# A change to a kernel

A Trainium2 kernel in Tile. Each change is traced through the code before it is run; then its result is given, and at the end why.

## The inputs

From the reference program:

~~~python
D_MODEL = 1024
BATCH = 1
SEQ = 256
DEPTH = 2
HEAD_DIM = 64
ATTN_Q_HEADS = 8
ATTN_KV_HEADS = 2
WINDOW = 128
SGU_GROUPS = 4
SGU_GROUP_DIM = 64
SGU_CHUNK = 128
GLA_HEADS = 4
GLA_KEY_DIM = 64
GLA_VALUE_DIM = 64
GLA_GATE_RANK = 16
GLA_TAU = 16.0
GLA_CHUNK = 64
D_FF = 2816
RMS_EPS = 1e-6
NEG_INF = -1e30
ATTN_Q_W = ATTN_Q_HEADS * HEAD_DIM
ATTN_KV_W = ATTN_KV_HEADS * HEAD_DIM
SGU_W = SGU_GROUPS * SGU_GROUP_DIM
GLA_QK_W = GLA_HEADS * GLA_KEY_DIM
GLA_V_W = GLA_HEADS * GLA_VALUE_DIM
MIX_W = ATTN_Q_W + SGU_W + GLA_V_W
IN_SPLITS = (ATTN_Q_W, ATTN_KV_W, ATTN_KV_W, SGU_W, SGU_W,
             GLA_QK_W, GLA_QK_W, GLA_V_W, GLA_V_W, GLA_GATE_RANK)
IN_W = ATTN_Q_W + 2 * ATTN_KV_W + 2 * SGU_W + 2 * GLA_QK_W + 2 * GLA_V_W + GLA_GATE_RANK
kernel_name = "hymba_style_swa_sgu_gla_macaron"
_drawn_inputs = setup_inputs
def setup_inputs(seed: int = 0) -> dict:
    key = jax.random.key(seed)
    ks = jax.random.split(key, 24)
    f32 = jnp.float32
    def nrm(k, shape, scale):
        return jax.random.normal(k, shape, f32) * scale
    def gain(k, shape):
        return 1.0 + 0.02 * jax.random.normal(k, shape, f32)
    L, D, F = DEPTH, D_MODEL, D_FF
    return {
        "x": nrm(ks[0], (BATCH, SEQ, D), 1.0),
        "ffn1_norm": gain(ks[1], (L, D)),
        "ffn1_w_gate": nrm(ks[2], (L, D, F), D ** -0.5),
        "ffn1_w_up": nrm(ks[3], (L, D, F), D ** -0.5),
        "ffn1_w_down": nrm(ks[4], (L, F, D), F ** -0.5),
        "mix_norm": gain(ks[5], (L, D)),
        "w_in": nrm(ks[6], (L, D, IN_W), D ** -0.5),
        "attn_q_norm": gain(ks[7], (L, HEAD_DIM)),
        "attn_k_norm": gain(ks[8], (L, HEAD_DIM)),
        "attn_sinks": nrm(ks[9], (L, ATTN_Q_HEADS), 1.0),
        "sgu_v_norm": gain(ks[10], (L, SGU_W)),
        "sgu_w": nrm(ks[11], (L, SGU_GROUPS, SGU_CHUNK, SGU_CHUNK), SGU_CHUNK ** -0.5),
        "sgu_b": 1.0 + 0.1 * jax.random.normal(ks[12], (L, SGU_GROUPS, SGU_CHUNK), f32),
        "gla_w_gate_up": nrm(ks[13], (L, GLA_GATE_RANK, GLA_QK_W), GLA_GATE_RANK ** -0.5),
        "gla_b_gate": nrm(ks[14], (L, GLA_QK_W), 0.1),
        "gla_out_norm": gain(ks[15], (L, GLA_VALUE_DIM)),
        "w_out": nrm(ks[16], (L, MIX_W, D), MIX_W ** -0.5),
        "ffn2_norm": gain(ks[17], (L, D)),
        "ffn2_w_gate": nrm(ks[18], (L, D, F), D ** -0.5),
        "ffn2_w_up": nrm(ks[19], (L, D, F), D ** -0.5),
        "ffn2_w_down": nrm(ks[20], (L, F, D), F ** -0.5),
    }
def setup_inputs(seed=0):
    import zlib
    import numpy as np
    out = dict(_drawn_inputs(seed))
    spreads = {}
    factors = {'ffn1_norm': 4.033,
     'attn_q_norm': 8.0,
     'attn_k_norm': 8.0,
     'sgu_v_norm': 38.275,
     'gla_b_gate': 3.666,
     'gla_out_norm': 30.55,
     'ffn2_norm': 5.451,
     'attn_sinks': 8.0,
     'sgu_b': 5.538}
    for name, (base, spread) in spreads.items():
        noise = np.random.default_rng([zlib.crc32(name.encode()), seed]).standard_normal(out[name].shape)
        drawn = base * np.exp(spread * noise) if base else spread * noise
        out[name] = __import__('jax').numpy.asarray(drawn.astype(out[name].dtype))
    for name, factor in factors.items():
        out[name] = (out[name] * factor).astype(out[name].dtype)
    return out
~~~

## The kernel

This version passes the check below.

~~~python
from contextlib import ExitStack
import concourse.bass as bass
import concourse.tile as tile
from concourse import mybir
from concourse.masks import make_identity
from concourse._compat import with_exitstack
F32 = mybir.dt.float32
F32R = mybir.dt.float32r
BF16 = mybir.dt.bfloat16
U32 = mybir.dt.uint32
AF = mybir.ActivationFunctionType
ALU = mybir.AluOpType
AX = mybir.AxisListType
ENG = mybir.EngineType
P = 128
D = 1024
KC = D // P
DFF = 2816
FB = 256
NJ = DFF // FB
L = 2
EPS = 1e-6
NEG = -1e30
W_IN = (512, 272, 512, 512, 512)
UW = 1024
RAW_BUFS = 4
HL_BUFS = 10
class Op:
    __slots__ = ("eng", "cost", "call", "deps", "succ", "rank", "bulk", "index", "end", "left", "ready")
    def __init__(self, eng, cost, call, bulk, index):
        self.eng, self.cost, self.call, self.bulk, self.index = eng, cost, call, bulk, index
        self.deps, self.succ, self.rank, self.end, self.ready = set(), [], 0.0, 0.0, 0.0
class Plan:
    LAT = 0.15
    SLACK = 0.5
    DMA_LAT = 2.0
    def __init__(self, nc):
        self.nc = nc
        self.ops = []
        self.hist = {}
        self.psum = set()
        self.last_bulk = None
    def _region(self, ap):
        t = ap.tensor.name
        dims = [tuple(x) for x in ap.ap]
        row, parts = dims[0]
        first, off = divmod(ap.offset, row)
        size = 2 if ap.dtype == BF16 else 4
        pm = 0
        for q in range(first // 32, (first + parts - 1) // 32 + 1):
            pm |= 1 << q
        if t in self.psum:
            return t, pm, 1
        spans = [(off, 1)]
        for step, n in sorted(dims[1:], key=lambda d: d[0]):
            if step == 0 or n == 1:
                continue
            out = []
            for a, w in spans:
                if step <= w:
                    out.append((a, w + step * (n - 1)))
                else:
                    out.extend((a + i * step, w) for i in range(n))
            spans = out
        fm = 0
        for a, w in spans:
            a, b = a * size // 32, ((a + w) * size - 1) // 32
            fm |= ((1 << (b - a + 1)) - 1) << a
        return t, pm, fm
    def add(self, eng, cost, call, writes, reads, bulk=False, after=()):
        op = Op(eng, cost, call, bulk, len(self.ops))
        for ap, w in [(a, True) for a in writes] + [(a, False) for a in reads]:
            t, pm, fm = self._region(ap)
            bank = t in self.psum
            kept = []
            for entry in self.hist.get(t, ()):
                o, p2, f2, w2 = entry
                hit = pm & p2 and fm & f2
                if o is not op and ((hit and (w or w2)) or (bank and o.eng != eng)):
                    op.deps.add(o)
                if not (w and o is not op and hit and p2 & ~pm == 0 and f2 & ~fm == 0):
                    kept.append(entry)
            kept.append((op, pm, fm, w))
            self.hist[t] = kept
        op.deps.update(after)
        if bulk:
            if self.last_bulk is not None:
                op.deps.add(self.last_bulk)
            self.last_bulk = op
        self.ops.append(op)
        return op
    def _space(self, *aps):
        return any(a.tensor.name in self.psum for a in aps)
    def mm(self, out, lhsT, rhs, start=True, stop=True, bulk=False):
        n = rhs.free_size()
        cost = n / 2400.0 + 0.003 if lhsT.dtype == F32R else 4 * n / 2400.0 + 0.005
        return self.add("PE", cost, lambda: self.nc.tensor.matmul(out, lhsT, rhs, start=start, stop=stop),
                        [out], [lhsT, rhs], bulk)
    def turn(self, out, in_, ident):
        return self.add("PE", 0.056 if in_.dtype == F32R else 0.109, lambda: self.nc.tensor.transpose(out=out, in_=in_, identity=ident),
                        [out], [in_, ident])
    def act(self, out, in_, func=AF.Copy, scale=1.0, bias=0.0, accum=None, extra=0.0, after=()):
        cost = ((61 if self._space(in_) else 112) + out.free_size()) / 1200.0 + extra
        reads, writes, kw = [in_], [out], {}
        for name, v in (("scale", scale), ("bias", bias)):
            if not isinstance(v, float):
                reads.append(v)
                cost += 0.093
        if accum is not None:
            writes.append(accum)
            kw["accum_out"] = accum
            cost += 0.093
        if func != AF.Copy:
            kw["bias"] = bias
        if func == AF.Copy and isinstance(scale, float) and scale == 1.0:
            call = lambda: self.nc.scalar.copy(out=out, in_=in_)
        else:
            call = lambda: self.nc.scalar.activation(out=out, in_=in_, func=func, scale=scale, **kw)
        return self.add("ACT", cost, call, writes, reads, after=after)
    def vec(self, name, after=(), **kw):
        aps = {k: v for k, v in kw.items() if hasattr(v, "tensor")}
        writes = [v for k, v in aps.items() if k in ("out", "accum_out")]
        reads = [v for k, v in aps.items() if k not in ("out", "accum_out")]
        n = max(v.free_size() for v in aps.values())
        psum = self._space(*aps.values())
        if name in ("tensor_scalar", "tensor_copy") and not psum:
            n //= 2
        cost = ((62 if psum else 66) + n) / 960.0
        cost += 0.063 * any(k.startswith("scalar") for k in aps)
        return self.add("DVE", cost, lambda: getattr(self.nc.vector, name)(**kw), writes, reads, after=after)
    def power(self, out, in0, in1):
        return self.add("POOL", 0.3 + 0.165 * out.free_size(),
                        lambda: self.nc.gpsimd.tensor_tensor(out=out, in0=in0, in1=in1, op=ALU.pow), [out], [in0, in1])
    def pool(self, cost, call, writes, reads=()):
        return self.add("POOL", cost, call, writes, reads)
    def load(self, out, in_):
        nbytes = out.free_size() * out.partition_size() * 4
        return self.add("DMA", max(0.1, nbytes / 360e3), lambda: self.nc.sync.dma_start(out=out, in_=in_), [out], [])
    def load_small(self, out, in_):
        return self.add("ACT", 0.1, lambda: self.nc.scalar.dma_start(out=out, in_=in_), [out], [])
    def store(self, out, in_, queue):
        eng, dma = (("DMA", self.nc.sync), ("ACT", self.nc.scalar))[queue]
        return self.add(eng, 0.1, lambda: dma.dma_start(out=out, in_=in_), [], [in_])
    def _lat(self, a, b):
        if a.eng == "DMA":
            return self.DMA_LAT + (self.SLACK if b.eng == "PE" else 0.0)
        if a.eng == b.eng:
            return 0.0 if a.eng == "PE" else 0.05
        return self.LAT + (self.SLACK if b.eng == "PE" else 0.0)
    def issue(self):
        for op in self.ops:
            op.left = len(op.deps)
            for d in op.deps:
                d.succ.append(op)
        for op in reversed(self.ops):
            op.rank = op.cost + max((self._lat(op, s) + s.rank for s in op.succ), default=0.0)
        engines = ("PE", "ACT", "DVE", "POOL", "DMA")
        free = dict.fromkeys(engines, 0.0)
        waiting = {e: [] for e in engines}
        for op in self.ops:
            if op.left == 0:
                waiting[op.eng].append(op)
        todo = len(self.ops)
        while todo:
            best = None
            for e in engines:
                if not waiting[e]:
                    continue
                t = max(free[e], min(o.ready for o in waiting[e]))
                if best is None or t < best[0]:
                    best = (t, e)
            t, e = best
            op = max((o for o in waiting[e] if o.ready <= t), key=lambda o: (not o.bulk, o.rank, -o.index))
            waiting[e].remove(op)
            op.call()
            free[e] = op.end = t + op.cost
            todo -= 1
            for s in op.succ:
                s.ready = max(s.ready, op.end + self._lat(op, s))
                s.left -= 1
                if s.left == 0:
                    waiting[s.eng].append(s)
        self.total = max(free.values())
@with_exitstack
def hybrid_trunk(ctx: ExitStack, tc: tile.TileContext, x_in, norms, w_gu1, w_d1, w_in, w_out,
                 w_gu2, w_d2, pcol, prow, sgu_wT, gla_wg, out):
    nc = tc.nc
    pl = Plan(nc)
    sb = ctx.enter_context(tc.tile_pool(name="sb", bufs=1))
    ps = ctx.enter_context(tc.tile_pool(name="ps", bufs=1, space=bass.MemoryType.PSUM))
    def tile_(name, *shape, dtype=F32, rows=P):
        return sb.tile([rows] + list(shape), dtype, tag=name, name=name)
    class Ring:
        def __init__(self, name, n, *shape, dtype=F32):
            self.tiles = [tile_(f"{name}{i}", *shape, dtype=dtype) for i in range(n)]
            self.i = -1
        def __call__(self):
            self.i += 1
            return self.tiles[self.i % len(self.tiles)]
    banks = {}
    for name in ("acc0", "acc1", "acc2", "acc3", "gu0", "gu1", "tr0", "tr1"):
        banks[name] = ps.tile([P, 512], F32, tag=name, name=name)
        pl.psum.add(banks[name].tensor.name)
    turns = {"gu": 0, "tr": 0}
    def bank(kind):
        if kind in turns:
            turns[kind] ^= 1
            return banks[f"{kind}{turns[kind]}"]
        return banks[kind]
    def cut(ap, pattern, **kw):
        return ap.rearrange(pattern, **kw)
    def spread(ap, shape):
        return ap.unsqueeze(len(ap.shape)).broadcast_to(shape)
    ident, ident_r = tile_("ident", P), tile_("ident_r", P, dtype=F32R)
    mhalf = tile_("mhalf", 8)
    amask = tile_("amask", 2, P)
    tri, upp, bdm = tile_("tri", P), tile_("upp", P), tile_("bdm", P)
    gcol = tile_("gcol", 3 * L, KC)
    xt = [tile_(f"x{t}", D) for t in range(2)]
    hT = [[tile_(f"h{t}{i}", KC, P, dtype=F32R) for i in range(2)] for t in range(2)]
    mix_a = [tile_(f"ma{i}", 2, 4, P, dtype=F32R) for i in range(2)]
    mix_b = [cut(hT[1][i], "p (t c) q -> p t c q", t=2) for i in range(2)]
    q_hl = tile_("q_hl", 8, 2, 64, dtype=F32R)
    a_third = [cut(cut(q_hl[:, 4 * i:4 * i + 4], "p h a d -> p (h a d)"), "p (t f q) -> p t f q", t=2, f=2)
               for i in range(2)]
    uv = tile_("uv", 2, 512)
    vn = uv[:, :, 256:512]
    E = [cut(cut(uv, "p t c -> p (t c)"), "p (h k q) -> p h k q", h=8, k=1), tile_("e1", 8, 2, P)]
    flat = cut(E[1], "p h k q -> p (h k q)")
    acts = [flat[:, i * FB:(i + 1) * FB] for i in range(4)]
    gates_ = [flat[:, (4 + i) * FB:(5 + i) * FB] for i in range(2)]
    hg = Ring("hg", 2, 4, P)
    junk = cut(E[0], "p h k q -> p (h k q)").bitcast(BF16)[:, 0:D]
    raws = Ring("raw", RAW_BUFS, UW)
    his, los = Ring("wh", HL_BUFS, UW, dtype=F32R), Ring("wl", HL_BUFS, UW, dtype=F32R)
    rings = {}
    def small(name, n, depth=4):
        if name not in rings:
            rings[name] = Ring(name, depth, n)
        return rings[name]()
    col, row = tile_("col", 6), tile_("row", 328)
    sinks, og, vg = row[:, 0:8], row[:, 8:72], row[:, 72:328]
    wg = tile_("wg", 256, rows=17)
    wsT = tile_("wsT", 4, P)
    kT = [tile_(f"kT{i}", 2, 2, P, dtype=F32R) for i in range(2)]
    kgain = tile_("kgain", 1)
    lrT = tile_("lrT", 2, P, rows=17)
    v_pad = tile_("v_pad", 2, 2, 4, 64)
    kst = tile_("kst", 3, 256)
    attnT = tile_("attnT", 2, 2, 2, P)
    qn_ring = Ring("qn", 1, 8, 64)
    va = [tile_(f"va{t}", P) for t in range(2)]
    lr = [tile_(f"lr{t}", 16) for t in range(2)]
    kn = [tile_(f"kn{t}", 2, 2, 64) for t in range(2)]
    glog = tile_("glog", 2, 256)
    ep, em = tile_("ep", 2, 2, P), tile_("em", 2, 2, P)
    dec = tile_("dec", 2, 2, 2)
    qk = [tile_(f"qk{t}", 512) for t in range(2)]
    cg = tile_("cg", 2, 256)
    S = tile_("S", 3, 2, P)
    t2 = Ring("t2", 3, 512)
    class Unit:
        def __init__(self, src, width):
            self.src, self.width, self.h = src, width, None
        def split(self):
            w = self.width
            raw, self.h, self.l = raws(), his(), los()
            pl.load(raw[:, :w], self.src)
            pl.act(self.h[:, :w], raw[:, :w])
            for a, b in ((0, w // 2), (w // 2, w)):
                pl.vec("tensor_tensor", out=self.l[:, a:b], in0=raw[:, a:b], in1=self.h[:, a:b].bitcast(F32),
                       op=ALU.subtract)
    def units_of(src, width, n):
        return [Unit(src[:, i * width:(i + 1) * width], width) for i in range(n)]
    def ready(units):
        for u in units:
            if u.h is None:
                u.split()
    g = nc.gpsimd
    def select(t, pattern, base, mult, cmp, fill):
        pl.pool(0.3, lambda: g.affine_select(out=t, in_=t, pattern=pattern, base=base, channel_multiplier=mult,
                                             compare_op=cmp, fill=fill), [t], [t])
    def fill(t, v):
        pl.pool(0.1 + t.free_size() / 1100.0, lambda: g.memset(t, v), [t])
    pl.pool(0.5, lambda: make_identity(nc, ident), [ident])
    pl.vec("tensor_copy", out=ident_r, in_=ident)
    fill(mhalf, -0.5)
    pl.load_small(gcol, norms)
    for t in range(2):
        for n in range(2):
            s = slice(n * 512, (n + 1) * 512)
            pl.load(xt[t][:, s], x_in[t * P:(t + 1) * P, s])
    def constants():
        fill(lrT, 1.0)
        for t in (v_pad, kst, attnT, amask, bdm):
            fill(t, 0.0)
        select(amask[:, 0, :], [[1, P]], 0, -1, ALU.is_gt, NEG)
        select(amask[:, 1, :], [[-1, P]], 0, 1, ALU.is_ge, NEG)
        fill(tri, 1.0 / 16.0)
        fill(tri[0:64, 64:128], 0.0)
        select(tri, [[1, P]], 0, -1, ALU.is_ge, 0.0)
        fill(upp, 1.0 / 16.0)
        fill(upp[64:128, 0:64], 0.0)
        select(upp, [[-1, P]], 0, 1, ALU.is_gt, 0.0)
        fill(bdm[0:64, 0:64], 1.0)
        fill(bdm[64:128, 64:128], 1.0)
    rstd = [None, None]
    last_silu = [None]
    def rsqrt_mean(name, n, ssum, scale):
        v = small("v" + name, n)
        pl.vec("tensor_scalar", out=v, in0=ssum, scalar1=scale, scalar2=EPS, op0=ALU.mult, op1=ALU.add)
        r = small("r" + name, n)
        pl.power(r, v, mhalf[:, :n])
        return r
    def split_psum(hi, lo, src):
        pl.act(hi, src)
        pl.vec("tensor_tensor", out=lo, in0=src, in1=hi.bitcast(F32), op=ALU.subtract)
    def mm3(dst, ah, al, wh, wl, start, stop):
        for i, (lhs, rhs) in enumerate(((ah, wh), (ah, wl), (al, wh))):
            pl.mm(dst, lhs, rhs, start=start and i == 0, stop=stop and i == 2, bulk=True)
    def residual(t, acc, scale, step):
        for c in range(0, D, step):
            s = slice(c, c + step)
            pl.vec("scalar_tensor_tensor", out=xt[t][:, s], in0=acc[c // 512][:, c % 512:c % 512 + step],
                   scalar=scale, in1=xt[t][:, s], op0=ALU.mult, op1=ALU.add)
    def norm(t, i):
        hi, lo = hT[t]
        for n in range(2):
            s = slice(4 * n, 4 * n + 4)
            tr = cut(bank("tr"), "p (k q) -> p k q", k=4)
            for k in range(4):
                pl.turn(tr[:, k, :], xt[t][:, (4 * n + k) * P:(4 * n + k + 1) * P], ident)
            h = hg()
            pl.vec("tensor_tensor", out=h, in0=tr, in1=spread(gcol[:, i, s], [P, 4, P]), op=ALU.mult)
            pl.act(hi[:, s, :], h)
            pl.vec("tensor_tensor", out=lo[:, s, :], in0=h, in1=hi[:, s, :].bitcast(F32), op=ALU.subtract)
        ss = small("ss1", 1)
        pl.act(junk, xt[t], AF.Square, accum=ss)
        rstd[t] = rsqrt_mean("n", 1, ss, 1.0 / D)
    def ffn_phase(l, gu, dn):
        acc = [[banks["acc0"], banks["acc1"]], [banks["acc2"], banks["acc3"]]]
        g_units = [units_of(gu[l, j], UW, 4) for j in range(NJ)]
        d_units = [units_of(dn[l, j], UW, 2) for j in range(NJ)]
        act_tiles = {}
        aT = [[cut(mix_a[i][:, s], "p (t f) q -> p t f q", t=2) for i in range(2)] for s in range(2)] + [a_third]
        def gate_up(j, t):
            o = bank("gu")
            hi, lo = hT[t]
            for kc in range(KC):
                u = g_units[j][kc // 2]
                s = slice((kc % 2) * 512, (kc % 2) * 512 + 512)
                mm3(o, hi[:, kc, :], lo[:, kc, :], u.h[:, s], u.l[:, s], kc == 0, kc == KC - 1)
            sg, a = gates_[t], acts[2 * (j % 2) + t]
            pl.act(sg, o[:, 0:FB], AF.Silu, scale=rstd[t], extra=1.283 if j == 0 and t == 0 else 0.0)
            last_silu[0] = pl.ops[-1]
            pl.vec("scalar_tensor_tensor", out=a, in0=o[:, FB:2 * FB], scalar=rstd[t], in1=sg,
                   op0=ALU.mult, op1=ALU.mult)
            act_tiles[j, t] = a
        def turn_act(j):
            tr = cut(bank("tr"), "p (t f q) -> p t f q", t=2, f=2)
            for t in range(2):
                for f in range(2):
                    pl.turn(tr[:, t, f, :], act_tiles[j, t][:, f * P:(f + 1) * P], ident)
            split_psum(aT[j % 3][0], aT[j % 3][1], tr)
        def down(j, t):
            hi, lo = aT[j % 3]
            for f, n in ((0, 0), (1, 0), (0, 1), (1, 1)):
                u = d_units[j][f]
                s = slice(n * 512, (n + 1) * 512)
                mm3(acc[t][n], hi[:, t, f, :], lo[:, t, f, :], u.h[:, s], u.l[:, s],
                    j == 0 and f == 0, j == NJ - 1 and f == 1)
        for j in range(NJ):
            ready(g_units[j])
            gate_up(j, 0)
            if j > 0:
                turn_act(j - 1)
            gate_up(j, 1)
            if j > 0:
                ready(d_units[j - 1])
                down(j - 1, 0)
                if j < NJ - 2:
                    down(j - 1, 1)
                elif j == NJ - 1:
                    down(j - 2, 1)
        turn_act(NJ - 1)
        ready(d_units[NJ - 1])
        def finish_a():
            down(NJ - 1, 0)
            return acc[0]
        def finish_b():
            down(NJ - 2, 1)
            down(NJ - 1, 1)
            return acc[1]
        return finish_a, finish_b, 0.5
    def mix_phase(l):
        pl.load(col, pcol[l])
        pl.load(row, prow[l].partition_broadcast(P))
        pl.vec("tensor_tensor", out=kgain, in0=col[:, 0:1], in1=col[:, 1:2], op=ALU.mult)
        pl.load(wg, gla_wg[l])
        pl.load(wsT, sgu_wT[l])
        select(wsT, [[0, 4], [1, P]], 0, -1, ALU.is_ge, 0.0)
        off, i_units = 0, []
        for n in W_IN:
            us = []
            for s in (2, 2, 2, 2) if n == 512 else (3, 3, 2):
                us.append((Unit(w_in[l, :, off:off + s * n], s * n), s))
                off += s * n
            i_units.append(us)
        o_units = units_of(w_out[l], D, KC)
        def proj(i, t, name):
            n = W_IN[i]
            ready([u for u, _ in i_units[i]])
            o = banks[name]
            hi, lo = hT[t]
            kc = 0
            for u, s in i_units[i]:
                for q in range(s):
                    c = slice(q * n, (q + 1) * n)
                    mm3(o[:, :n], hi[:, kc, :], lo[:, kc, :], u.h[:, c], u.l[:, c], kc == 0, kc == KC - 1)
                    kc += 1
            return o
        def group_rs(src, n, scale=1.0):
            sq = cut(t2()[:, :n * 64], "p (g c) -> p g c", c=64)
            pl.act(sq, src, AF.Square, scale=scale)
            ssum = small(f"ss{n}", n)
            pl.vec("tensor_reduce", out=ssum, in_=sq, axis=AX.X, op=ALU.add)
            return rsqrt_mean(f"g{n}", n, ssum, 1.0 / 64)
        def queries(t, o):
            o = cut(o, "p (h d) -> p h d", d=64)
            r = group_rs(o, 8, rstd[t])
            rr = small("rr8", 8)
            pl.vec("tensor_scalar", out=rr, in0=r, scalar1=rstd[t], scalar2=None, op0=ALU.mult)
            qn = qn_ring()
            pl.vec("tensor_tensor", out=qn, in0=o, in1=spread(rr, [P, 8, 64]), op=ALU.mult)
            pl.act(q_hl[:, :, 0, :], qn)
            pl.vec("tensor_tensor", out=q_hl[:, :, 1, :], in0=qn, in1=q_hl[:, :, 0, :].bitcast(F32), op=ALU.subtract)
            for i in range(2):
                b = bank("tr")
                tr = cut(b.bitcast(F32R), "p (c q) -> p c q", c=4)
                for c in range(4):
                    pl.turn(tr[:, c, :], cut(q_hl[:, 4 * i + c], "p a d -> p (a d)"), ident_r)
                dst, src = mix_a[i][:, t], cut(b, "p (c q) -> p c q", c=4)
                if i == 0:
                    pl.act(dst, src)
                else:
                    pl.vec("tensor_copy", out=dst, in_=src)
        def keys_values(t, o):
            pl.vec("tensor_scalar", out=lr[t], in0=o[:, 256:272], scalar1=rstd[t], scalar2=None, op0=ALU.mult)
            ko = cut(o[:, 0:128], "p (h d) -> p h d", d=64)
            r = group_rs(ko, 2, rstd[t])
            rr = small("rr2", 2)
            pl.vec("tensor_scalar", out=rr, in0=r, scalar1=rstd[t], scalar2=None, op0=ALU.mult)
            pl.vec("tensor_tensor", out=kn[t], in0=ko.unsqueeze(2).broadcast_to([P, 2, 2, 64]),
                   in1=rr.unsqueeze(2).unsqueeze(3).broadcast_to([P, 2, 2, 64]), op=ALU.mult)
            pl.act(va[t], o[:, 128:256], scale=rstd[t])
            tr = cut(bank("tr"), "p (c q) -> p c q", c=4)
            pl.turn(tr[0:16, 2, :], lr[t], ident)
            for g in range(2):
                pl.turn(tr[:, g, :], cut(kn[t][:, g], "p a d -> p (a d)"), ident)
            pl.vec("tensor_copy", out=lrT[0:16, t, :], in_=tr[0:16, 2, :])
            pl.act(kT[0][:, :, t, :], tr[:, 0:2, :], scale=kgain)
            pl.vec("scalar_tensor_tensor", out=kT[1][:, :, t, :], in0=tr[:, 0:2, :], scalar=kgain,
                   in1=kT[0][:, :, t, :].bitcast(F32), op0=ALU.mult, op1=ALU.subtract)
        def decay():
            z = cut(bank("gu"), "p (t c) -> p t c", t=2)
            for t in range(2):
                pl.mm(z[:, t, :], lrT[:, t, :], wg)
            a = cut(t2(), "p (t c) -> p t c", t=2)
            load = pl.add("ACT", 1.283, lambda: nc.scalar.preload_act_table_set("natural_log_exp_and_others"),
                          [], [], after=[last_silu[0]])
            pl.act(a, z, AF.Abs, after=[load])
            pl.act(a, a, AF.Exp, scale=-1.0)
            pl.act(a, a, AF.Ln, bias=1.0)
            pl.vec("scalar_tensor_tensor", out=glog, in0=z, scalar=0.0, in1=a, op0=ALU.min, op1=ALU.subtract)
            bT = cut(bank("gu"), "p (t r c) -> p t r c", t=2, r=2)
            for t in range(2):
                for p in range(2):
                    pl.mm(bT[:, t, p, :], glog[:, t, p * P:(p + 1) * P], tri)
            pl.act(ep, bT, AF.Exp)
            pl.act(em, bT, AF.Exp, scale=-1.0)
            bl = cut(bank("gu"), "p (t c) -> p t c", t=2)
            for t in range(2):
                pl.mm(bl[:, t, :], upp, glog[:, t, :])
            pl.act(kst[0:64, 0:3:2, :], bl[0:64], AF.Exp)
            pl.act(kst[64:128, 1, :], bl[64:128, 0], AF.Exp)
            pl.vec("tensor_copy", out=dec, in_=ep[:, :, :, 63::64])
        def gla_qk(t, o):
            pl.act(qk[t], o, scale=rstd[t])
            tr = cut(bank("tr"), "p (c q) -> p c q", c=4)
            for c in range(4):
                pl.turn(tr[:, c, :], qk[t][:, c * P:(c + 1) * P], ident)
            pl.vec("scalar_tensor_tensor", out=ep[:, t], in0=tr[:, 0:2, :], scalar=0.125, in1=ep[:, t],
                   op0=ALU.mult, op1=ALU.mult)
            pl.vec("tensor_tensor", out=em[:, t], in0=tr[:, 2:4, :], in1=em[:, t], op=ALU.mult)
            for c in range(2 - t):
                s = slice(64 * c, 64 * c + 64)
                n = 2 * t + c
                pl.vec("tensor_tensor", out=kst[s, n, :], in0=qk[t][s, 256:512], in1=kst[s, n, :], op=ALU.mult)
        def gla_scores():
            for par in range(2):
                s = slice(64 * par, 64 * par + 64)
                sc = cut(bank("gu"), "p (c q) -> p c q", c=4)
                for t in range(2):
                    for p in range(2):
                        pl.mm(sc[:, 2 * t + p, :], em[s, t, p, :], ep[s, t, p, :])
                dst = cut(attnT[:, par], "p t r c -> p (t r) c")
                mask = tri.bitcast(U32).unsqueeze(1).broadcast_to([P, 4, P])
                pl.add("DVE", 0.6, lambda dst=dst, mask=mask, sc=sc: nc.vector.copy_predicated(dst, mask, sc),
                       [dst], [mask, sc])
        def gla_vg(t, o):
            pl.act(v_pad[:, t, :, 0:4:3, :], cut(o[:, 0:256], "p (r a e) -> p r a e", r=2, a=2), scale=rstd[t])
            pl.vec("tensor_scalar", out=cg[:, t, :], in0=o[:, 256:512], scalar1=rstd[t], scalar2=None, op0=ALU.mult)
        def gla_state():
            d0 = cut(bank("gu"), "p (c r e) -> p c r e", c=2, r=2)
            for c in range(2):
                for p in range(2):
                    pl.mm(d0[:, c, p, :], kst[:, c, p * P:(p + 1) * P], v_pad[:, 0, p, 0:4:3, :])
            pl.vec("tensor_tensor", out=cut(S[:, 0:2], "p c r e -> p (c r) e"), in0=cut(d0, "p c r e -> p (c r) e"),
                   in1=bdm.unsqueeze(1).broadcast_to([P, 4, P]), op=ALU.mult)
            d1 = cut(bank("gu")[:, 0:256], "p (r e) -> p r e", r=2)
            for p in range(2):
                pl.mm(d1[:, p, :], kst[:, 2, p * P:(p + 1) * P], v_pad[:, 1, p, 0:4:3, :])
            pl.vec("tensor_tensor", out=S[:, 2], in0=d1, in1=bdm.unsqueeze(1).broadcast_to([P, 2, P]), op=ALU.mult)
            for n in (1, 2):
                for p in range(2):
                    pl.vec("scalar_tensor_tensor", out=S[:, n, p, :], in0=S[:, n - 1, p, :],
                           scalar=dec[:, n // 2, p, n % 2:n % 2 + 1], in1=S[:, n, p, :], op0=ALU.mult, op1=ALU.add)
        def gla_out():
            o = cut(bank("gu"), "p (t r e) -> p t r e", t=2, r=2)
            for t in range(2):
                for p in range(2):
                    for par in range(2):
                        if par == 1:
                            for c in range(2):
                                n = 2 * t + c
                                if n > 0:
                                    s = slice(64 * c, 64 * c + 64)
                                    pl.mm(o[s, t, p, :], ep[:, t, p, s], S[:, n - 1, p, :], start=False, stop=False)
                        pl.mm(o[:, t, p, :], attnT[:, par, t, p, :], v_pad[:, t, p, 2 * par:2 * par + 2, :],
                              start=par == 0, stop=par == 1)
            o8 = cut(o, "p t r (a e) -> p (t r a) e", a=2)
            r = group_rs(o8, 8)
            on = qn_ring()
            pl.vec("tensor_tensor", out=on, in0=o8, in1=spread(r, [P, 8, 64]), op=ALU.mult)
            return on
        def out_gate(after):
            th = cut(t2(), "p (t c) -> p t c", t=2)
            pl.act(th, cg, AF.Tanh, scale=0.5, after=after)
            pl.vec("scalar_tensor_tensor", out=cg, in0=th, scalar=1.0, in1=cg, op0=ALU.add, op1=ALU.mult)
            c8 = cut(cg, "p t (h e) -> p (t h) e", e=64)
            pl.vec("scalar_tensor_tensor", out=c8, in0=c8, scalar=0.5,
                   in1=og.unsqueeze(1).broadcast_to([P, 8, 64]), op0=ALU.mult, op1=ALU.mult)
        def gla_turn(on):
            pl.vec("tensor_tensor", out=on, in0=on, in1=cut(cg, "p t (h e) -> p (t h) e", e=64), op=ALU.mult)
            tr = cut(bank("tr"), "p (t r q) -> p t r q", t=2, r=2)
            for t in range(2):
                for p in range(2):
                    pl.turn(tr[:, t, p, :], on[:, 4 * t + 2 * p:4 * t + 2 * p + 2, :], ident)
            split_psum(mix_b[0][:, :, 0:2, :], mix_b[1][:, :, 0:2, :], tr)
        def scores(t):
            km = slice(0, 2) if t else slice(1, 2)
            mx = small("mx", 8, 2)
            for b in range(4):
                sc = cut(bank("gu"), "p (h k q) -> p h k q", h=2, k=2)
                for g in range(2):
                    h = 2 * b + g
                    q = mix_a[h // 4][:, t, h % 4, :]
                    for i in range(2):
                        pl.mm(sc[:, g], q, kT[i][:, g] if t else kT[i][:, :, 0, :], start=i == 0, stop=i == 1)
                for g in range(2):
                    h = 2 * b + g
                    pl.vec("tensor_tensor_reduce", out=E[t][:, h], in0=sc[:, g] if t else sc[:, g, g:g + 1],
                           in1=amask[:, km, :], scale=1.0, scalar=-3.0e38, op0=ALU.add, op1=ALU.max,
                           accum_out=mx[:, h:h + 1])
            return mx
        def softmax(t, mx):
            m, nm, es, sm, ri = (small(x, 8, 2) for x in ("m", "nm", "es", "sm", "ri"))
            pl.vec("scalar_tensor_tensor", out=m, in0=mx, scalar=0.125, in1=sinks, op0=ALU.mult, op1=ALU.max)
            pl.vec("tensor_scalar", out=nm, in0=m, scalar1=-1.0, scalar2=None, op0=ALU.mult)
            pl.vec("tensor_tensor", out=es, in0=sinks, in1=m, op=ALU.subtract)
            pl.act(es, es, AF.Exp)
            for h in range(8):
                pl.act(E[t][:, h], E[t][:, h], AF.Exp, scale=0.125, bias=nm[:, h:h + 1], accum=sm[:, h:h + 1])
            last = pl.ops[-1]
            pl.vec("tensor_tensor", out=sm, in0=sm, in1=es, op=ALU.add)
            pl.vec("reciprocal", out=ri, in_=sm)
            for h in range(8):
                pl.vec("tensor_scalar", out=E[t][:, h], in0=E[t][:, h], scalar1=ri[:, h:h + 1], scalar2=None,
                       op0=ALU.mult)
            return last
        def values(t):
            av = cut(banks["acc3"], "p (c q) -> p c q", c=4)
            kbs = (0, 1) if t else (0,)
            for i in kbs:
                for g in range(2):
                    tr = cut(bank("tr"), "p (c q) -> p c q", c=4)
                    for c in range(4):
                        pl.turn(tr[:, c, :], E[t][:, 2 * c + g, i, :], ident)
                    pT = hg()
                    if g == 0:
                        pl.act(pT, tr)
                    else:
                        pl.vec("tensor_copy", out=pT, in_=tr)
                    pl.mm(av[64 * g:64 * g + 64], va[i][:, 64 * g:64 * g + 64], pT, start=i == 0, stop=i == kbs[-1])
            split_psum(mix_a[0][:, t], mix_a[1][:, t], av)
        def sgu_in(t, o, after):
            pl.act(uv[:, t, :], o, AF.Gelu_apprx_tanh, scale=rstd[t], extra=0.0 if t else 1.283, after=after)
            v4 = cut(vn[:, t, :], "p (g c) -> p g c", c=64)
            r = group_rs(v4, 4)
            pl.vec("tensor_tensor", out=v4, in0=v4, in1=spread(r, [P, 4, 64]), op=ALU.mult)
            pl.vec("tensor_tensor", out=vn[:, t, :], in0=vn[:, t, :], in1=vg, op=ALU.mult)
        def sgu_out():
            s4 = cut(bank("gu"), "p (g t c) -> p g t c", g=4, t=2)
            for g in range(4):
                pl.mm(s4[:, g], wsT[:, g, :], vn[:, :, 64 * g:64 * g + 64])
            y = cut(t2(), "p (t c) -> p t c", t=2)
            for g in range(4):
                c = slice(64 * g, 64 * g + 64)
                pl.vec("scalar_tensor_tensor", out=y[:, :, c], in0=s4[:, g], scalar=col[:, 2 + g:3 + g],
                       in1=uv[:, :, c], op0=ALU.add, op1=ALU.mult)
            tr = cut(bank("tr"), "p (t r q) -> p t r q", t=2, r=2)
            for t in range(2):
                for p in range(2):
                    pl.turn(tr[:, t, p, :], y[:, t, p * P:(p + 1) * P], ident)
            split_psum(mix_b[0][:, :, 2:4, :], mix_b[1][:, :, 2:4, :], tr)
        queries(0, proj(0, 0, "acc0"))
        queries(1, proj(0, 1, "acc1"))
        keys_values(0, proj(1, 0, "acc2"))
        keys_values(1, proj(1, 1, "acc0"))
        decay()
        mx = scores(0)
        softmax(0, mx)
        gla_qk(0, proj(2, 0, "acc3"))
        gla_qk(1, proj(2, 1, "acc1"))
        mx = scores(1)
        gla_scores()
        values(0)
        last_exp = softmax(1, mx)
        gla_vg(0, proj(3, 0, "acc2"))
        gla_vg(1, proj(3, 1, "acc0"))
        gla_state()
        on = gla_out()
        values(1)
        sgu_in(0, proj(4, 0, "acc1"), [last_exp])
        sgu_in(1, proj(4, 1, "acc2"), [last_exp])
        out_gate([last_exp])
        gla_turn(on)
        sgu_out()
        acc = [[banks["acc0"], banks["acc1"]], [banks["acc3"], banks["acc2"]]]
        def out_chunk(c, t):
            ready([o_units[c]])
            m = mix_a if c < 4 else mix_b
            u = o_units[c]
            for n in range(2):
                s = slice(n * 512, (n + 1) * 512)
                mm3(acc[t][n], m[0][:, t, c % 4, :], m[1][:, t, c % 4, :], u.h[:, s], u.l[:, s], c == 0, c == KC - 1)
        for t in range(2):
            for c in range(4):
                out_chunk(c, t)
        for c in range(4, 6):
            out_chunk(c, 0)
        def finish_a():
            for c in range(6, 8):
                out_chunk(c, 0)
            return acc[0]
        def finish_b():
            for c in range(4, 8):
                out_chunk(c, 1)
            return acc[1]
        return finish_a, finish_b, 1.0
    for t in range(2):
        norm(t, 0)
    n_norm = 0
    for l in range(L):
        for kind in range(3):
            if kind == 1:
                fa, fb, sc = mix_phase(l)
            else:
                fa, fb, sc = ffn_phase(l, *((w_gu1, w_d1) if kind == 0 else (w_gu2, w_d2)))
            n_norm += 1
            if n_norm == 1:
                constants()
            for t, f in enumerate((fa, fb)):
                acc = f()
                if n_norm < 3 * L:
                    residual(t, acc, sc, 512)
                    norm(t, n_norm)
                else:
                    residual(t, acc, sc, 256)
                    for n in range(4):
                        s = slice(n * 256, (n + 1) * 256)
                        pl.store(out[t * P:(t + 1) * P, s], xt[t][:, s], n % 2)
    with tc.manual_schedule(engines={ENG.PE, ENG.Activation, ENG.DVE, ENG.Pool, ENG.SP}):
        pl.issue()
def _layout(inp):
    import numpy as np
    a = {k: np.ascontiguousarray(v) for k, v in inp.items()}
    def tiles(w):
        return np.ascontiguousarray(w)
    def gate_up(g, u):
        gu = np.stack([g.reshape(L, KC, P, NJ, FB), u.reshape(L, KC, P, NJ, FB)], axis=4)
        return tiles(gu.transpose(0, 3, 2, 1, 4, 5)).reshape(L, NJ, P, KC * 2 * FB)
    def down(w):
        return tiles(w.reshape(L, NJ, 2, P, D).transpose(0, 1, 3, 2, 4)).reshape(L, NJ, P, 2 * D)
    w = a["w_in"]
    aq = w[:, :, 0:512].reshape(L, D, 2, 4, 64).transpose(0, 1, 3, 2, 4).reshape(L, D, 512)
    kvl = np.concatenate([w[:, :, 512:768], w[:, :, 2304:2320]], axis=2)
    groups = [aq, kvl, w[:, :, 1280:1792], w[:, :, 1792:2304], w[:, :, 768:1280]]
    w_in = np.concatenate(
        [g.reshape(L, KC, P, g.shape[2]).transpose(0, 2, 1, 3).reshape(L, P, -1) for g in groups], axis=2)
    w = a["w_out"]
    att = w[:, 0:512].reshape(L, 2, 4, 64, D).transpose(0, 2, 1, 3, 4).reshape(L, 512, D)
    wo = np.concatenate([att, w[:, 768:1024], w[:, 512:768]], axis=1)
    w_out = wo.reshape(L, KC, P, D).transpose(0, 2, 1, 3).reshape(L, P, KC * D)
    norms = np.stack([a["ffn1_norm"], a["mix_norm"], a["ffn2_norm"]], axis=1)
    norms = norms.reshape(3 * L, KC, P).transpose(2, 0, 1)
    qg, kg = a["attn_q_norm"], a["attn_k_norm"]
    pcol = np.concatenate([np.concatenate([qg, qg], axis=1)[:, :, None], np.concatenate([kg, kg], axis=1)[:, :, None],
                           a["sgu_b"].transpose(0, 2, 1)], axis=2)
    sinks = a["attn_sinks"].reshape(L, 2, 4).transpose(0, 2, 1).reshape(L, 8)
    prow = np.concatenate([sinks, a["gla_out_norm"], a["sgu_v_norm"]], axis=1)
    wsT = a["sgu_w"].transpose(0, 3, 1, 2)
    wg = np.concatenate([a["gla_w_gate_up"], a["gla_b_gate"][:, None, :]], axis=1)
    return [
        ("x", a["x"].reshape(256, D)),
        ("norms", norms),
        ("w_gu1", gate_up(a["ffn1_w_gate"], a["ffn1_w_up"])),
        ("w_d1", down(a["ffn1_w_down"])),
        ("w_in", w_in),
        ("w_out", w_out),
        ("w_gu2", gate_up(a["ffn2_w_gate"], a["ffn2_w_up"])),
        ("w_d2", down(a["ffn2_w_down"])),
        ("pcol", pcol),
        ("prow", prow),
        ("sgu_wT", wsT),
        ("gla_wg", wg),
    ]
def kernel(**inputs):
    import numpy as np
    import concourse.bacc as bacc
    from concourse.bass_utils import run_bass_kernel_spmd
    nc = bacc.Bacc("TRN2", target_bir_lowering=False, num_devices=1)
    arrays, args = {}, []
    for name, v in _layout(inputs):
        v = np.ascontiguousarray(v)
        arrays[f"in_{name}"] = v
        args.append(nc.dram_tensor(f"in_{name}", v.shape, mybir.dt.from_np(v.dtype), kind="ExternalInput").ap())
    args.append(nc.dram_tensor("out", (256, D), F32, kind="ExternalOutput").ap())
    with tile.TileContext(nc) as tc:
        hybrid_trunk(tc, *args)
    r = run_bass_kernel_spmd(nc, [arrays], core_ids=[0])
    return r.results[0]["out"].reshape(1, 256, D)
~~~

## The check

Each version is built for the chip and then run in the instruction-level simulator with its race detector on. The run must end, and the outputs must be finite and agree with the reference within bounds. A version can fail by a data race, a semaphore race, a deadlock, NaN or inf, wrong values, a read of memory that it has not written, or a refusal by the build. The simulator fills memory that was never written with NaN and refuses most reads of bytes that still belong to an earlier tile. Tile gives a tile its slot at its first write; tiles of one tag take their slots in the order in which the code first writes them, while other ready work may be reordered; a deadlock over slots is found when the kernel is built. The race detector takes semaphore waits and drains, with what follows from them, as order. Queue order serves between TensorE's matmuls and transposes, except in the row-tile case below; on another engine it does not order a compute instruction's write after an earlier compute instruction's read, whatever the distance. It also counts as data races, when nothing orders them, two engines on one PSUM bank and 32-partition quadrant, reads included; two matmuls from different row tiles of one tiling mode into one bank and quadrant; and two Pool instructions in which different Q7 cores both read or both write the same 16 partitions, the cores being counted from each operand's start partition. A wait on an engine's compute instruction covers its earlier compute instructions. Most reads of SBUF or PSUM bytes last written under another tensor's name are refused, padding included.

## Change 1, to the kernel above

~~~diff
--- before.py
+++ after.py
@@ -93,7 +93,7 @@
         return any(a.tensor.name in self.psum for a in aps)
     def mm(self, out, lhsT, rhs, start=True, stop=True, bulk=False):
         n = rhs.free_size()
-        cost = n / 2400.0 + 0.003 if lhsT.dtype == F32R else 4 * n / 2400.0 + 0.005
+        cost = n / 2400.0 + 0.012 if lhsT.dtype == F32R else 4 * n / 2400.0 + 0.005
         return self.add("PE", cost, lambda: self.nc.tensor.matmul(out, lhsT, rhs, start=start, stop=stop),
                         [out], [lhsT, rhs], bulk)
     def turn(self, out, in_, ident):
@@ -202,7 +202,11 @@
         banks[name] = ps.tile([P, 512], F32, tag=name, name=name)
         pl.psum.add(banks[name].tensor.name)
     turns = {"gu": 0, "tr": 0}
+    wide_turn = [0]
     def bank(kind):
+        if kind == "wide":
+            wide_turn[0] += 1
+            return banks[("gu0", "tr0", "gu1", "tr1")[wide_turn[0] % 4]]
         if kind in turns:
             turns[kind] ^= 1
             return banks[f"{kind}{turns[kind]}"]
@@ -217,7 +221,9 @@
     tri, upp, bdm = tile_("tri", P), tile_("upp", P), tile_("bdm", P)
     gcol = tile_("gcol", 3 * L, KC)
     xt = [tile_(f"x{t}", D) for t in range(2)]
-    hT = [[tile_(f"h{t}{i}", KC, P, dtype=F32R) for i in range(2)] for t in range(2)]
+    hx = tile_("hx", KC, 2, 2 * P, dtype=F32R)
+    hT = [[hx[:, :, i, t * P:(t + 1) * P] for i in range(2)] for t in range(2)]
+    ones, R = tile_("ones", P), tile_("R", 2 * P)
     mix_a = [tile_(f"ma{i}", 2, 4, P, dtype=F32R) for i in range(2)]
     mix_b = [cut(hT[1][i], "p (t c) q -> p t c q", t=2) for i in range(2)]
     q_hl = tile_("q_hl", 8, 2, 64, dtype=F32R)
@@ -229,6 +235,7 @@
     flat = cut(E[1], "p h k q -> p (h k q)")
     acts = [flat[:, i * FB:(i + 1) * FB] for i in range(4)]
     gates_ = [flat[:, (4 + i) * FB:(5 + i) * FB] for i in range(2)]
+    zs = [flat[:, i * 512:(i + 1) * 512] for i in range(4)]
     hg = Ring("hg", 2, 4, P)
     junk = cut(E[0], "p h k q -> p (h k q)").bitcast(BF16)[:, 0:D]
     raws = Ring("raw", RAW_BUFS, UW)
@@ -291,6 +298,7 @@
             s = slice(n * 512, (n + 1) * 512)
             pl.load(xt[t][:, s], x_in[t * P:(t + 1) * P, s])
     def constants():
+        fill(ones, 1.0)
         fill(lrT, 1.0)
         for t in (v_pad, kst, attnT, amask, bdm):
             fill(t, 0.0)
@@ -340,6 +348,7 @@
     def ffn_phase(l, gu, dn):
         acc = [[banks["acc0"], banks["acc1"]], [banks["acc2"], banks["acc3"]]]
         g_units = [units_of(gu[l, j], UW, 4) for j in range(NJ)]
+        z_turn = [0]
         d_units = [units_of(dn[l, j], UW, 2) for j in range(NJ)]
         act_tiles = {}
         aT = [[cut(mix_a[i][:, s], "p (t f) q -> p t f q", t=2) for i in range(2)] for s in range(2)] + [a_third]
@@ -356,6 +365,33 @@
             pl.vec("scalar_tensor_tensor", out=a, in0=o[:, FB:2 * FB], scalar=rstd[t], in1=sg,
                    op0=ALU.mult, op1=ALU.mult)
             act_tiles[j, t] = a
+        def row_scale():
+            b = bank("tr")
+            d = hg()
+            for t in range(2):
+                pl.vec("tensor_scalar", out=d[:, t, :], in0=ident, scalar1=rstd[t], scalar2=None, op0=ALU.mult)
+                pl.mm(b[:, t * P:(t + 1) * P], ones, d[:, t, :])
+            pl.act(R, b[:, 0:2 * P])
+        def gate_up_turned(j, b):
+            z = zs[z_turn[0] % 4]
+            z_turn[0] += 1
+            for i in range(2):
+                u, o = g_units[j][2 * b + i], bank("wide")
+                for kc in range(KC):
+                    c = slice(kc * P, (kc + 1) * P)
+                    pl.mm(o, u.h[:, c], hx[:, kc], start=kc == 0, stop=False, bulk=True)
+                    pl.mm(o[:, 256:512], u.l[:, c], hx[:, kc, 0, :], start=False, stop=kc == KC - 1, bulk=True)
+                pl.act(z[:, i * 256:(i + 1) * 256], o[:, 256:512])
+                pl.vec("tensor_tensor", out=z[:, i * 256:(i + 1) * 256], in0=o[:, 0:256],
+                       in1=z[:, i * 256:(i + 1) * 256], op=ALU.add)
+            z2 = cut(z, "p (i q) -> p i q", i=2)
+            pl.vec("tensor_tensor", out=z2, in0=z2, in1=R.unsqueeze(1).broadcast_to([P, 2, 256]), op=ALU.mult)
+            pl.act(z[:, 0:256], z[:, 0:256], AF.Silu)
+            last_silu[0] = pl.ops[-1]
+            a = z[:, 256:512]
+            pl.vec("tensor_tensor", out=a, in0=a, in1=z[:, 0:256], op=ALU.mult)
+            hi, lo = (x[:, :, b, :] for x in aT[j % 3])
+            split_psum(hi, lo, cut(a, "p (t q) -> p t q", t=2))
         def turn_act(j):
             tr = cut(bank("tr"), "p (t f q) -> p t f q", t=2, f=2)
             for t in range(2):
@@ -369,20 +405,22 @@
                 s = slice(n * 512, (n + 1) * 512)
                 mm3(acc[t][n], hi[:, t, f, :], lo[:, t, f, :], u.h[:, s], u.l[:, s],
                     j == 0 and f == 0, j == NJ - 1 and f == 1)
-        for j in range(NJ):
+        ready(g_units[0])
+        gate_up(0, 0)
+        gate_up(0, 1)
+        row_scale()
+        for j in range(1, NJ):
             ready(g_units[j])
-            gate_up(j, 0)
-            if j > 0:
-                turn_act(j - 1)
-            gate_up(j, 1)
-            if j > 0:
-                ready(d_units[j - 1])
-                down(j - 1, 0)
-                if j < NJ - 2:
-                    down(j - 1, 1)
-                elif j == NJ - 1:
-                    down(j - 2, 1)
-        turn_act(NJ - 1)
+            gate_up_turned(j, 0)
+            if j == 1:
+                turn_act(0)
+            gate_up_turned(j, 1)
+            ready(d_units[j - 1])
+            down(j - 1, 0)
+            if j < NJ - 2:
+                down(j - 1, 1)
+            elif j == NJ - 1:
+                down(j - 2, 1)
         ready(d_units[NJ - 1])
         def finish_a():
             down(NJ - 1, 0)
@@ -699,7 +737,9 @@
         return np.ascontiguousarray(w)
     def gate_up(g, u):
         gu = np.stack([g.reshape(L, KC, P, NJ, FB), u.reshape(L, KC, P, NJ, FB)], axis=4)
-        return tiles(gu.transpose(0, 3, 2, 1, 4, 5)).reshape(L, NJ, P, KC * 2 * FB)
+        first = gu[:, :, :, :1].transpose(0, 3, 2, 1, 4, 5).reshape(L, 1, P, KC * 2 * FB)
+        rest = gu[:, :, :, 1:].reshape(L, KC, P, NJ - 1, 2, 2, P).transpose(0, 3, 2, 5, 4, 1, 6)
+        return np.concatenate([first, rest.reshape(L, NJ - 1, P, KC * 2 * FB)], axis=1)
     def down(w):
         return tiles(w.reshape(L, NJ, 2, P, D).transpose(0, 1, 3, 2, 4)).reshape(L, NJ, P, 2 * D)
     w = a["w_in"]
~~~

### Trace

1. The diff, in order.
- `mm`: the F32R cost constant rises from 0.003 to 0.012. This feeds the scheduler's ranks only.
- `bank("wide")`: cycles over gu0, tr0, gu1, tr1 and leaves `turns` alone.
- `hT`: four tiles become views of one tile `hx` [P, 8, 2, 256] F32R. New tiles are `ones` [P,128] and `R` [P,256].
- `zs`: four 512-wide views of `e1`, the first three over the same bytes as `acts` and `gates_`.
- `constants()`: gains `fill(ones, 1.0)`.
- `ffn_phase`: gains `z_turn`, `row_scale` and `gate_up_turned`. Block 0 keeps `gate_up`; blocks 1..10 use the turned form.
- `_layout.gate_up`: block 0 keeps its old layout and blocks 1..10 get a new one.

2. Cost. Can a changed cost break order? `issue` only calls an op once `left == 0`, so every order consistent with `deps` remains respected. Correctness then rests on what `add` records. `add` builds deps from `self.hist` at the moment of the call: an access depends only on entries added earlier in program text.

3. `hx` views. `hx[:, :, i, t*P:(t+1)*P]` has steps 512 and 1, offset i*256+t*128. In `_region`, step 1 gives width 128, then step 512 > 128 gives eight spans. `hx[:, kc]` has steps 256 and 1, which merge to one span of 512. `mix_b` splits the KC dim into (2,4), uniform step 512, a legal view. Overlaps are detected since the tensor name is now shared. The h tiles took 4 × 4096 = 16384 bytes and `hx` takes 8·2·256·4 = 16384.

4. Space. Growth is 512 + 1024 = 1536 bytes. The large items: wh and wl 81920, raw 16384, hx 16384, x 8192, ma 8192, e1 8192, t2 6144; the sum of everything with 32-byte padding comes to about 206700 bytes. The usable amount is about 208 KiB = 212992. It fits with about 6 KiB spare.

5. Layout. `gu` is (L, KC, P, NJ, 2, FB). `rest` reshapes to (L, KC, P, 10, gu, b, 128) and transposes to (L, 10, P, b, gu, KC, 128). Each (b, gu) pair is 8·128 = 1024 columns = one unit, index 2b+gu. `g_units[j][2 * b + i]` with `c = kc*P` matches for j = 1 and j = 10. Block 0 keeps (KC, 2, FB), which `gate_up(0, t)` reads. This is consistent.

6. Turned matmuls. lhsT is u.h [128,128] and rhs is hx[:, kc], 512 columns into one 2 KiB bank. The kc=0 start clears the bank's bits and writes all 512 columns. The second matmul, `o[:, 256:512]` with `start=False`, adds u.l times the high part onto the written columns. Columns 0:256 hold hi·hi and 256:512 hold hi·lo plus lo·hi, and their sum is the wanted product. Columns 0:256 never see `stop=True`; the Trainium skill states that last_mm has no observable effect on hardware. The evacuation is legal: ACT reads PSUM, then DVE takes one PSUM input and one SBUF input.

7. Bank use. `_region` returns full overlap within a bank per quadrant mask, and `bank and o.eng != eng` adds dependencies across engines. With gu and tr drawn by both counters, a same-bank reuse in program order is still serialised by the history. No collision arises.

8. `row_scale`. Intent: ones.T @ diag(rstd[t]) gives rstd of column q on every partition. `d` [P,4,128] receives slots 0 and 1 from DVE before the matmuls read them. `ident` and `rstd` are written before. Who writes `ones`? The only writer is `fill(ones, 1.0)` inside `constants()`.

9. When is `constants()` called? In the main loop at l=0, kind=0: `fa, fb, sc = ffn_phase(l, ...)` runs first, and its body calls `row_scale()` directly, not in a deferred finish function. Only afterwards comes `n_norm += 1` and `if n_norm == 1: constants()`. So both `pl.mm(b[:, t * P:(t + 1) * P], ones, d[:, t, :])` ops are added while `hist` has no entry for `ones`. They get no dependency on any writer. Later `fill(ones)` finds the two matmul reads with `w` true and adds them to its own deps. `issue` therefore calls the memset only after both matmuls, on every schedule. The first layer's matmuls read `ones` before anything has written it. This is certain, and costs cannot change it.

10. Other places, briefly. `zs[0]` is flat[0:512], exactly acts[0] and acts[1], where block 0 left `act_tiles[0, 0]` and `act_tiles[0, 1]`. At j=1, `gate_up_turned(1, 0)` takes z = zs[0] and is added before `turn_act(0)`. Is the turn protected? History makes the turn depend on z's writes instead, so it transposes block 1's values as block 0's activations. That would be a second certain fault, giving wrong values.

11. `split_psum` on `a`: source [P,2,128], dst aT view at f=b, shape [P,2,128]. The `a_third` and mix_a views match. The j=2 trip uses zs[2], zs[3] (bytes of `gates_`), whose readers are already recorded. These are sound.

12. Weighing: the unwritten `ones` read is met in the first feed-forward phase. The affected R multiplies z before the first turned block's activations can complete. The simulator's fill for such memory is NaN, but the cause and first event is the read itself. The overwritten activations of block 0 rank behind it. The forecast is a failure by a read of never-written memory.

Verdict before the run: it reads memory that it has not written, or goes out of bounds (chance of passing: 2 in 100).

### Result

The version read memory that it had not written, or went out of bounds.

~~~text
RuntimeError: Attempt to read data for sbuf tensor ones_80 (id: 17) accessed memory that's uninitialized
~~~

## Trying a fix

Steps 8 and 9 found this: `ones_80` in the message is the tile `ones`, whose matmul reads in `row_scale` are recorded before `fill(ones, 1.0)`. The fill must be recorded before the first phase. Step 10's overwrite of `acts` needs `z_turn` started at 1.

~~~diff
--- before.py
+++ after.py
@@ -293,4 +293,5 @@
     pl.vec("tensor_copy", out=ident_r, in_=ident)
     fill(mhalf, -0.5)
+    fill(ones, 1.0)
     pl.load_small(gcol, norms)
     for t in range(2):
@@ -299,5 +300,4 @@
             pl.load(xt[t][:, s], x_in[t * P:(t + 1) * P, s])
     def constants():
-        fill(ones, 1.0)
         fill(lrT, 1.0)
         for t in (v_pad, kst, attnT, amask, bdm):
@@ -349,5 +349,5 @@
         acc = [[banks["acc0"], banks["acc1"]], [banks["acc2"], banks["acc3"]]]
         g_units = [units_of(gu[l, j], UW, 4) for j in range(NJ)]
-        z_turn = [0]
+        z_turn = [1]
         d_units = [units_of(dn[l, j], UW, 2) for j in range(NJ)]
         act_tiles = {}
~~~

The fill is recorded beside `fill(mhalf, -0.5)`, so both matmuls depend on it. Block 1 then takes `zs[1]` and `zs[2]`; `zs[0]` is first rewritten at block 2, after `turn_act(0)` has recorded its reads. No tile grows. The remaining risk is a fault hidden so far, such as the bank half that never sees `stop=True`; it weighs little against the consistent layout and dependencies. Chance of passing: 87 in 100.

The patched version passed the check.

The run confirms that the patch with both parts passes the check; the patched version was not run on a chip. No run tested the `z_turn` hunk alone, so the code, not the result, speaks for it. The patch cures both faults and gives up no part of the change and no overlap that the code shows. The fill need not come before the whole first phase, as the try says: it need only be recorded before `row_scale` records its matmuls. The second could also be mended by recording `turn_act(0)` before block 1's turned calls.

## Why change 1 failed

The rule is the code's own: `add` takes dependencies from accesses already in `self.hist`, so a fill recorded after a read becomes the read's successor. The check refuses the unwritten read. Before the change, `constants()` filled only tiles first read in `mix_phase`, and `acts` alternated by `j % 2`, with each turn recorded before its pair was reused. A view over old bytes needs the same: old reads recorded first.

A chip would be harmed too (not run). The matmuls would use whatever that SBUF held, so `R`, which scales every turned block of the first feed-forward phase, would be wrong unless those bytes happened to hold 1.0. The code settles this.

The trace in hindsight. The forecast was right. Step 9 decided it, after step 8 found the single writer.

- Step 1, "This feeds the scheduler's ranks only": `op.cost` also sets `free[e] = op.end = t + op.cost`, and through it each successor's `ready` time. Step 2's conclusion stands, since an op is still called only when `left == 0`.
- Step 9, "while `hist` has no entry for `ones`": true for the first matmul only. The second finds the first one's read; neither finds a write.
- Step 11, "zs[2], zs[3] (bytes of `gates_`)": `gates_` is `flat[1024:1536]`, which is `zs[2]` alone; `zs[3]` is `flat[1536:2048]`.

The space sum recounts to 206688 bytes. The failing run does not reach step 10's second fault, which the code bears out. The patched version lacks it, since its turned blocks start at `zs[1]`, the bytes of `acts[2]` and `acts[3]`, which block 0 leaves unused.

To carry over. When a change adds a constant tile to a program whose dependencies come from the order of recording, check that its fill is recorded before its first read is, and that a write through a new view of a buffer is recorded only after the last read of the old values in the same bytes.
